# Ordering of the shared per-block softmax statistics between the vector and scalar engines in the dilated prompt attention

A Trainium2 kernel in raw Bass, reviewed for correctness before it was run.

## The reference

~~~python
import jax, jax.numpy as jnp
from jax import lax
import numpy as np
D_MODEL = 1024
BATCH = 1
SEQ = 1024
DEPTH = 2
DEC_BATCH = 8
DEC_SEQ = 1
PAST_LEN = 4096
PAGE_SIZE = 128
HEAD_DIM = 64
A_WIDTH = D_MODEL // 2
CONV_W = 3
B_HEADS = (D_MODEL // 2) // HEAD_DIM
B_KV_HEADS = 2
SWA_WINDOW = 128
C_WIDTH = D_MODEL // 2
POOL_WINDOWS = (2, 4, 8, 16)
POOL_GROUPS = len(POOL_WINDOWS)
POOL_GC = C_WIDTH // POOL_GROUPS
POOL_PAD = max(POOL_WINDOWS) - 1
D_HEADS = (D_MODEL // 2) // HEAD_DIM
DIL_PATTERNS = ((128, 1), (512, 4), (2048, 16))
DIL_MAX_WINDOW = max(w for w, _ in DIL_PATTERNS)
MEM_LEN = 256
CA_HEADS = 4
CA_HEAD_DIM = D_MODEL // CA_HEADS
FFN_HIDDEN = -(-8 * D_MODEL // (3 * 256)) * 256
N_EVEN = (DEPTH + 1) // 2
N_ODD = DEPTH // 2
EVEN_IN = 3 * A_WIDTH + (B_HEADS + 2 * B_KV_HEADS) * HEAD_DIM
EVEN_SPLITS = (A_WIDTH, 2 * A_WIDTH, 3 * A_WIDTH, 3 * A_WIDTH + B_HEADS * HEAD_DIM,
               3 * A_WIDTH + (B_HEADS + B_KV_HEADS) * HEAD_DIM)
EVEN_MIX = A_WIDTH + B_HEADS * HEAD_DIM
ODD_IN = C_WIDTH + 3 * D_HEADS * HEAD_DIM
ODD_SPLITS = (C_WIDTH, C_WIDTH + D_HEADS * HEAD_DIM, C_WIDTH + 2 * D_HEADS * HEAD_DIM)
ODD_MIX = C_WIDTH + D_HEADS * HEAD_DIM
RMS_EPS = 1e-6
NEG_INF = -1e30
kernel_name = "hybrid_conv_swa_pool_dilated_decoder_step"
def rms_norm(x, g):
    xf = x.astype(jnp.float32)
    y = xf * lax.rsqrt(jnp.mean(xf * xf, axis=-1, keepdims=True) + RMS_EPS)
    return (y * g.astype(jnp.float32)).astype(x.dtype)
def attend(q, k, v, mask):
    *lead, tq, h, dh = q.shape
    hk = k.shape[-2]
    qg = q.reshape(*lead, tq, hk, h // hk, dh)
    s = jnp.einsum("...qhgd,...khd->...hgqk", qg, k, preferred_element_type=jnp.float32) * (dh ** -0.5)
    s = jnp.where(mask[..., None, None, :, :], s, NEG_INF)
    lse = jax.nn.logsumexp(s, axis=-1)
    p = jnp.exp(s - lse[..., None]).astype(v.dtype)
    o = jnp.einsum("...hgqk,...khd->...qhgd", p, v).reshape(*lead, tq, h, dh)
    lse = jnp.swapaxes(lse.reshape(*lead, h, tq), -1, -2)
    return o, lse
def band_attn(q, k, v, window):
    bn, L, h, dh = q.shape
    blk = window
    nb = -(-L // blk)
    pad = nb * blk - L
    qb = jnp.pad(q, ((0, 0), (0, pad), (0, 0), (0, 0))).reshape(bn, nb, blk, h, dh)
    def key_blocks(a):
        a = jnp.pad(a, ((0, 0), (blk, pad), (0, 0), (0, 0))).reshape(bn, nb + 1, blk, a.shape[2], dh)
        return jnp.concatenate([a[:, :-1], a[:, 1:]], axis=2)
    kb, vb = key_blocks(k), key_blocks(v)
    ki = jnp.arange(2 * blk)
    delta = (jnp.arange(blk)[:, None] + blk) - ki[None, :]
    kabs = (jnp.arange(nb)[:, None, None] - 1) * blk + ki[None, None, :]
    mask = (delta >= 0)[None] & (delta <= window)[None] & (kabs >= 0)
    o, lse = attend(qb, kb, vb, mask)
    return o.reshape(bn, nb * blk, h, dh)[:, :L], lse.reshape(bn, nb * blk, h)[:, :L]
def apply_sinks(o, lse, sinks):
    gate = jax.nn.sigmoid(lse - sinks.astype(jnp.float32))
    return (o * gate[..., None]).astype(o.dtype)
def combine_branches(outs, lses):
    wts = jax.nn.softmax(jnp.stack(lses), axis=0)
    y = sum(wts[i][..., None] * outs[i] for i in range(len(outs)))
    return y.astype(outs[0].dtype)
def dilated_prompt(q, k, v):
    bn, L, h, dh = q.shape
    outs, lses = [], []
    for w, d in DIL_PATTERNS:
        def sub(a):
            return a.reshape(bn, L // d, d, a.shape[2], dh).transpose(0, 2, 1, 3, 4).reshape(bn * d, L // d, a.shape[2], dh)
        o, lse = band_attn(sub(q), sub(k), sub(v), w // d)
        outs.append(o.reshape(bn, d, L // d, h, dh).transpose(0, 2, 1, 3, 4).reshape(bn, L, h, dh))
        lses.append(lse.reshape(bn, d, L // d, h).transpose(0, 2, 1, 3).reshape(bn, L, h))
    return combine_branches(outs, lses)
def dilated_sample(q, k_buf, v_buf, k, v):
    bn, t, h, dh = q.shape
    nbuf = k_buf.shape[1]
    kc = jnp.concatenate([k_buf, k], axis=1)
    vc = jnp.concatenate([v_buf, v], axis=1)
    qpos = PAST_LEN + jnp.arange(t)
    outs, lses = [], []
    for w, d in DIL_PATTERNS:
        kpos = qpos[:, None] - d * jnp.arange(w // d + 1)[None, :]
        idx = jnp.clip(kpos - (PAST_LEN - nbuf), 0, nbuf + t - 1)
        o, lse = attend(q[:, :, None], kc[:, idx], vc[:, idx], (kpos >= 0)[:, None, :])
        outs.append(o[:, :, 0])
        lses.append(lse[:, :, 0])
    return combine_branches(outs, lses)
def short_conv(upad, w):
    L = upad.shape[1] - (CONV_W - 1)
    return sum(w[i] * upad[:, i:i + L] for i in range(CONV_W))
def pool_mix(upad, u, pos, pool_w, pool_scale):
    bn, L, c = u.shape
    cs = jnp.pad(jnp.cumsum(upad.astype(jnp.float32), axis=1), ((0, 0), (1, 0), (0, 0)))
    top = cs[:, POOL_PAD + 1:]
    means = []
    for g, w in enumerate(POOL_WINDOWS):
        sl = slice(g * POOL_GC, (g + 1) * POOL_GC)
        win_sum = top[:, :, sl] - cs[:, POOL_PAD + 1 - w:POOL_PAD + 1 - w + L, sl]
        cnt = jnp.minimum(pos + 1, w).astype(jnp.float32)[:, None]
        means.append(win_sum / cnt)
    dlt = (jnp.concatenate(means, axis=-1) - u.astype(jnp.float32)).astype(u.dtype)
    y = jnp.einsum("blgc,gcd->blgd", dlt.reshape(bn, L, POOL_GROUPS, POOL_GC), pool_w)
    return y.reshape(bn, L, c) * pool_scale
def even_mixer_prompt(h, w_in, conv_w, sinks, w_out):
    bn, L, _ = h.shape
    bg, cg, xa, q, k, v = jnp.split(h @ w_in, EVEN_SPLITS, axis=-1)
    u = cg * xa
    upad = jnp.concatenate([jnp.zeros((bn, CONV_W - 1, A_WIDTH), u.dtype), u], axis=1)
    ya = bg * short_conv(upad, conv_w)
    q = q.reshape(bn, L, B_HEADS, HEAD_DIM)
    k = k.reshape(bn, L, B_KV_HEADS, HEAD_DIM)
    v = v.reshape(bn, L, B_KV_HEADS, HEAD_DIM)
    o, lse = band_attn(q, k, v, SWA_WINDOW)
    yb = apply_sinks(o, lse, sinks)
    out = jnp.concatenate([ya, yb.reshape(bn, L, -1)], axis=-1) @ w_out
    keep = min(SWA_WINDOW, L)
    return out, u[:, L - (CONV_W - 1):], k[:, L - keep:], v[:, L - keep:]
def even_mixer_sample(h, conv_buf, k_buf, v_buf, w_in, conv_w, sinks, w_out):
    bn, t, _ = h.shape
    bg, cg, xa, q, k, v = jnp.split(h @ w_in, EVEN_SPLITS, axis=-1)
    upad = jnp.concatenate([conv_buf, cg * xa], axis=1)
    ya = bg * short_conv(upad, conv_w)
    q = q.reshape(bn, t, B_HEADS, HEAD_DIM)
    k = k.reshape(bn, t, B_KV_HEADS, HEAD_DIM)
    v = v.reshape(bn, t, B_KV_HEADS, HEAD_DIM)
    nbuf = k_buf.shape[1]
    kc = jnp.concatenate([k_buf, k], axis=1)
    vc = jnp.concatenate([v_buf, v], axis=1)
    qpos = PAST_LEN + jnp.arange(t)
    kpos = PAST_LEN - nbuf + jnp.arange(nbuf + t)
    delta = qpos[:, None] - kpos[None, :]
    o, lse = attend(q, kc, vc, (delta >= 0) & (delta <= SWA_WINDOW))
    yb = apply_sinks(o, lse, sinks)
    out = jnp.concatenate([ya, yb.reshape(bn, t, -1)], axis=-1) @ w_out
    return out, upad[:, -(CONV_W - 1):], k, v
def odd_mixer_prompt(h, w_in, pool_w, pool_scale, w_out):
    bn, L, _ = h.shape
    uc, q, k, v = jnp.split(h @ w_in, ODD_SPLITS, axis=-1)
    upad = jnp.concatenate([jnp.zeros((bn, POOL_PAD, C_WIDTH), uc.dtype), uc], axis=1)
    yc = pool_mix(upad, uc, jnp.arange(L), pool_w, pool_scale)
    q = q.reshape(bn, L, D_HEADS, HEAD_DIM)
    k = k.reshape(bn, L, D_HEADS, HEAD_DIM)
    v = v.reshape(bn, L, D_HEADS, HEAD_DIM)
    yd = dilated_prompt(q, k, v)
    out = jnp.concatenate([yc, yd.reshape(bn, L, -1)], axis=-1) @ w_out
    keep = min(DIL_MAX_WINDOW, L)
    return out, uc[:, L - POOL_PAD:], k[:, L - keep:], v[:, L - keep:]
def odd_mixer_sample(h, pool_buf, k_buf, v_buf, w_in, pool_w, pool_scale, w_out):
    bn, t, _ = h.shape
    uc, q, k, v = jnp.split(h @ w_in, ODD_SPLITS, axis=-1)
    upad = jnp.concatenate([pool_buf, uc], axis=1)
    yc = pool_mix(upad, uc, PAST_LEN + jnp.arange(t), pool_w, pool_scale)
    q = q.reshape(bn, t, D_HEADS, HEAD_DIM)
    k = k.reshape(bn, t, D_HEADS, HEAD_DIM)
    v = v.reshape(bn, t, D_HEADS, HEAD_DIM)
    yd = dilated_sample(q, k_buf, v_buf, k, v)
    out = jnp.concatenate([yc, yd.reshape(bn, t, -1)], axis=-1) @ w_out
    return out, upad[:, -POOL_PAD:], k, v
def memory_kv(mem, g, w_kv):
    bn, m, _ = mem.shape
    mk, mv = jnp.split(rms_norm(mem, g) @ w_kv, 2, axis=-1)
    return mk.reshape(bn, m, CA_HEADS, CA_HEAD_DIM), mv.reshape(bn, m, CA_HEADS, CA_HEAD_DIM)
def cross_attn(h, mk, mv, w_q, w_o):
    bn, L, _ = h.shape
    q = (h @ w_q).reshape(bn, L, CA_HEADS, CA_HEAD_DIM)
    o, _ = attend(q, mk, mv, jnp.ones((L, mk.shape[1]), dtype=bool))
    return o.reshape(bn, L, -1) @ w_o
def swiglu(h, w_in, w_out):
    g, u = jnp.split(h @ w_in, 2, axis=-1)
    return (jax.nn.silu(g) * u) @ w_out
def setup_inputs(seed: int = 0) -> dict:
    key = jax.random.key(seed)
    ks = iter(jax.random.split(key, 40))
    def nrm(shape, scale=1.0):
        return scale * jax.random.normal(next(ks), shape, jnp.float32)
    swa_keep = min(SWA_WINDOW, PAST_LEN)
    dil_keep = min(DIL_MAX_WINDOW, PAST_LEN)
    return {
        "x_prompt": nrm((BATCH, SEQ, D_MODEL)),
        "x_sample": nrm((DEC_BATCH, DEC_SEQ, D_MODEL)),
        "mem_prompt": nrm((BATCH, MEM_LEN, D_MODEL)),
        "cache_conv": nrm((N_EVEN, DEC_BATCH, CONV_W - 1, A_WIDTH)),
        "cache_swa_k": nrm((N_EVEN, DEC_BATCH, swa_keep, B_KV_HEADS, HEAD_DIM)),
        "cache_swa_v": nrm((N_EVEN, DEC_BATCH, swa_keep, B_KV_HEADS, HEAD_DIM)),
        "state_pool": nrm((N_ODD, DEC_BATCH, POOL_PAD, C_WIDTH)),
        "cache_dil_k": nrm((N_ODD, DEC_BATCH, dil_keep, D_HEADS, HEAD_DIM)),
        "cache_dil_v": nrm((N_ODD, DEC_BATCH, dil_keep, D_HEADS, HEAD_DIM)),
        "cache_mem_k": nrm((DEPTH, DEC_BATCH, MEM_LEN, CA_HEADS, CA_HEAD_DIM)),
        "cache_mem_v": nrm((DEPTH, DEC_BATCH, MEM_LEN, CA_HEADS, CA_HEAD_DIM)),
        "norm_mix": 1.0 + nrm((DEPTH, D_MODEL), 0.05),
        "norm_ca": 1.0 + nrm((DEPTH, D_MODEL), 0.05),
        "norm_mem": 1.0 + nrm((DEPTH, D_MODEL), 0.05),
        "norm_ffn": 1.0 + nrm((DEPTH, D_MODEL), 0.05),
        "norm_final": 1.0 + nrm((D_MODEL,), 0.05),
        "w_in_even": nrm((N_EVEN, D_MODEL, EVEN_IN), D_MODEL ** -0.5),
        "conv_w": nrm((N_EVEN, CONV_W, A_WIDTH), CONV_W ** -0.5),
        "sinks": nrm((N_EVEN, B_HEADS), 0.5),
        "w_out_even": nrm((N_EVEN, EVEN_MIX, D_MODEL), EVEN_MIX ** -0.5),
        "w_in_odd": nrm((N_ODD, D_MODEL, ODD_IN), D_MODEL ** -0.5),
        "pool_w": nrm((N_ODD, POOL_GROUPS, POOL_GC, POOL_GC), POOL_GC ** -0.5),
        "pool_scale": 1.0 + nrm((N_ODD, C_WIDTH), 0.1),
        "w_out_odd": nrm((N_ODD, ODD_MIX, D_MODEL), ODD_MIX ** -0.5),
        "w_ca_q": nrm((DEPTH, D_MODEL, CA_HEADS * CA_HEAD_DIM), D_MODEL ** -0.5),
        "w_ca_kv": nrm((DEPTH, D_MODEL, 2 * CA_HEADS * CA_HEAD_DIM), D_MODEL ** -0.5),
        "w_ca_o": nrm((DEPTH, CA_HEADS * CA_HEAD_DIM, D_MODEL), (CA_HEADS * CA_HEAD_DIM) ** -0.5),
        "w_ffn_in": nrm((DEPTH, D_MODEL, 2 * FFN_HIDDEN), D_MODEL ** -0.5),
        "w_ffn_out": nrm((DEPTH, FFN_HIDDEN, D_MODEL), FFN_HIDDEN ** -0.5),
    }
def reference(x_prompt, x_sample, mem_prompt, cache_conv, cache_swa_k, cache_swa_v, state_pool,
              cache_dil_k, cache_dil_v, cache_mem_k, cache_mem_v, norm_mix, norm_ca, norm_mem,
              norm_ffn, norm_final, w_in_even, conv_w, sinks, w_out_even, w_in_odd, pool_w,
              pool_scale, w_out_odd, w_ca_q, w_ca_kv, w_ca_o, w_ffn_in, w_ffn_out):
    xp, xs = x_prompt, x_sample
    conv_p, swak_p, swav_p, pool_p, dilk_p, dilv_p, memk_p, memv_p = [], [], [], [], [], [], [], []
    conv_s, swak_s, swav_s, pool_s, dilk_s, dilv_s = [], [], [], [], [], []
    for l in range(DEPTH):
        hp = rms_norm(xp, norm_mix[l])
        hs = rms_norm(xs, norm_mix[l])
        if l % 2 == 0:
            e = l // 2
            op, cp, kp, vp = even_mixer_prompt(hp, w_in_even[e], conv_w[e], sinks[e], w_out_even[e])
            os_, cs_, ks_, vs_ = even_mixer_sample(hs, cache_conv[e], cache_swa_k[e], cache_swa_v[e],
                                                  w_in_even[e], conv_w[e], sinks[e], w_out_even[e])
            conv_p.append(cp); swak_p.append(kp); swav_p.append(vp)
            conv_s.append(cs_); swak_s.append(ks_); swav_s.append(vs_)
        else:
            o = l // 2
            op, cp, kp, vp = odd_mixer_prompt(hp, w_in_odd[o], pool_w[o], pool_scale[o], w_out_odd[o])
            os_, cs_, ks_, vs_ = odd_mixer_sample(hs, state_pool[o], cache_dil_k[o], cache_dil_v[o],
                                                 w_in_odd[o], pool_w[o], pool_scale[o], w_out_odd[o])
            pool_p.append(cp); dilk_p.append(kp); dilv_p.append(vp)
            pool_s.append(cs_); dilk_s.append(ks_); dilv_s.append(vs_)
        xp = xp + op
        xs = xs + os_
        mk, mv = memory_kv(mem_prompt, norm_mem[l], w_ca_kv[l])
        memk_p.append(mk); memv_p.append(mv)
        xp = xp + cross_attn(rms_norm(xp, norm_ca[l]), mk, mv, w_ca_q[l], w_ca_o[l])
        xs = xs + cross_attn(rms_norm(xs, norm_ca[l]), cache_mem_k[l], cache_mem_v[l], w_ca_q[l], w_ca_o[l])
        xp = xp + swiglu(rms_norm(xp, norm_ffn[l]), w_ffn_in[l], w_ffn_out[l])
        xs = xs + swiglu(rms_norm(xs, norm_ffn[l]), w_ffn_in[l], w_ffn_out[l])
    y_prompt = rms_norm(xp, norm_final)
    y_sample = rms_norm(xs, norm_final)
    return (y_prompt, y_sample,
            jnp.stack(conv_p), jnp.stack(swak_p), jnp.stack(swav_p),
            jnp.stack(pool_p), jnp.stack(dilk_p), jnp.stack(dilv_p),
            jnp.stack(memk_p), jnp.stack(memv_p),
            jnp.stack(conv_s), jnp.stack(swak_s), jnp.stack(swav_s),
            jnp.stack(pool_s), jnp.stack(dilk_s), jnp.stack(dilv_s))
_drawn_inputs = setup_inputs
def setup_inputs(seed=0):
    import zlib
    import numpy as np
    out = dict(_drawn_inputs(seed))
    spreads = {}
    factors = {'norm_ca': 8.0, 'sinks': 8.0}
    for name, (base, spread) in spreads.items():
        noise = np.random.default_rng([zlib.crc32(name.encode()), seed]).standard_normal(out[name].shape)
        drawn = base * np.exp(spread * noise) if base else spread * noise
        out[name] = __import__('jax').numpy.asarray(drawn.astype(out[name].dtype))
    for name, factor in factors.items():
        out[name] = (out[name] * factor).astype(out[name].dtype)
    return out
~~~

## The kernel before

This version failed with a data race:

~~~text
RaceCondition: Single-core race (core 0)
WRITE(binv1_106) without proper synchronization with prior op READ(binv1_106) which is Activation instruction #799, but this WRITE is only synchronized with Activation instructions through #798.
Prior Instruction I-8936 : ACT Activation wait:S[biased]>=78 out=[dt.float32@mix1_90_set+7224:[[8256, 128], [1, 512]], dt.float32@den1_105_set+4:[[8, 128], [1, 1]]] in=[dt.float32@mix1_90_set+7224:[[8256, 128], [1, 512]], dt.float32@binv1_106_set+2:[[8, 128], [1, 1]], 0.125, 0] func=ActivationFunctionType.Exp 
Current Instruction I-11893 : DVE TensorScalarPtr wait:S[peaked]>=85 out=[dt.float32@binv1_106_set+2:[[8, 128], [1, 2]]] in=[dt.float32@peak1_104_set+4:[[8, 128], [1, 2]], -0.125] op0=AluOpType.mult reverse0=False op1=AluOpType.bypass reverse1=False apply_transpose=False is_tensor_scalar_addr=False is_scalar_tensor_tensor=False is_tensor_tensor_scan=False negate_second_output=False  update:S[biased]++1
~~~

Parts that the change does not touch are left out, as marked.

~~~python
from contextlib import ExitStack
import numpy as np
import concourse.bass as bass
from concourse import mybir
F32 = mybir.dt.float32
F32R = mybir.dt.float32r
ALU = mybir.AluOpType
ACT = mybir.ActivationFunctionType
AX_X = mybir.AxisListType.X
P = 128
D = 1024
SEQ = 1024
BATCH_S = 8
TOK = SEQ + BATCH_S
CH = D // P
TILE = TOK // 3
TILES = [(0, TILE), (TILE, 2 * TILE), (2 * TILE, TOK)]
MEM = 256
FFN = 2816
FFN_STEPS = FFN // 256
HEAD = 64
PAIRS = 4
CA_HEADS = 4
CONV_W = 3
POOL_WINDOWS = (2, 4, 8, 16)
POOL_PAD = 15
EPS = 1e-6
NEG = -1e30
DILATIONS = ((128, 1), (512, 4), (2048, 16))
QB = SEQ // P
GAINS = ["mix0", "mix1", "ca0", "ca1", "mem0", "mem1", "ffn0", "ffn1", "final"]
STASH = 22
JOBS = {"swa": [(qb, (0, 1)) for qb in reversed(range(QB))],
        "mem": [(qb, (0,)) for qb in range(QB)]}
STRIDE = {"swa": 256, "mem": 256}
RING = {"swa": 3, "mem": 2}
PIECES = [(qb, 4 * part, min(4, qb + 1 - 4 * part), part == 0, 4 * part + 4 > qb)
          for qb in reversed(range(QB)) for part in range(1 + qb // 4)]
SAMPLE_S = 8
SCORE_ORDER = list(range(SAMPLE_S)) + ["sample"] + list(range(SAMPLE_S, len(PIECES)))
TURN_ORDER = list(range(len(PIECES))) + ["sample"]
CLOSING = [k for k, piece in enumerate(PIECES) if piece[4]]
BIAS_ORDER = [k for k in SCORE_ORDER if k == "sample" or PIECES[k][4]]
DIL_KEY = {5: [("S", 0)]}
DIL_FILL = {1: [("S", 1)],
# ... lines 46 to 50 left out
DIL_DRAIN = {0: [("T", 10), ("V", 9)], 1: [("T", 11), ("V", 10)], 2: [("V", 11), ("T", "sample")], 3: [("V", "sample")],
             4: [("R", "sample")]}
def closing(k):
    return next(c for c in CLOSING if c >= k)
def tile_plan(name):
    three = lambda who: [(b, who) for b in range(3)]
# ... lines 57 to 77 left out
def job_events(n):
    return {e: n for e in ("scored", "peaked", "biased", "exped", "inverted", "normed", "turned", "turned_in",
                           "mixed", "mixed_out")} | {"drawn": 1, "redrawn": 1}
PER_TILE = {"squared": 1, "added": 1, "hi_ready": 1, "lo_ready": 1}
PER_NORM = {"zeroed": 1, "summed": 3, "rooted": 3, "rsqrted": 3}
MEM_NORM = {"mem_squared": 2, "mem_added": 3, "mem_summed": 1, "mem_rooted": 1, "mem_rsqrted": 1, "mem_hi": 2, "mem_lo": 2}
def phases():
# ... lines 85 to 87 left out
    for l in range(2):
# ... lines 89 to 93 left out
        else:
# ... lines 95 to 97 left out
            for i in range(PAIRS):
                out.append((f"att1_{i}", 1, 3 if i < PAIRS - 1 else 2,
                            {"q_spread": 1, "v_turned": 1, "v_ready": 1, "scored": n + 1, "peaked": n + 1,
                             "biased": len(BIAS_ORDER), "exped": n + 1, "summed_up": QB - 4, "inverted": QB + 1, "normed": 1,
                             "turned": n + 1, "turned_in": n + 1, "mixed": n + 1, "spread": QB, "laid": QB, "scaled": QB, "drawn": 1,
                             "redrawn": 1, "mixed_out": 1}))
        out.append((f"split{l}", 1, 0, {"hi_ready": 12, "lo_ready": 12}))
# ... lines 105 to 128 left out
PHASES = phases()
CREDIT = {"unit_split": 2, "unit_started": 1, "freed_dve": 4, "peaked": 1, "exped": 1,
          "turned": 1, "mixed_out": 1, "added": 2}
N_UNITS = sum(turns * units for _, turns, units, _ in PHASES)
# ... lines 133 to 160 left out
def first_slot(phase):
    return sum(turns * units for name, turns, units, _ in PHASES[:[p[0] for p in PHASES].index(phase)]) % 2
def freed_index(phase, p):
    plan = tile_plan(phase)
    return sum(w == plan[p][1] for _, w in plan[:p + 1])
SAMPLE_AT = {"swa": 1, "mem": 0}
# ... lines 167 to 169 left out
def order_s(kind, job):
    return scoring(kind).index(job)
def groups(kind, emptying=False):
    n, first = len(JOBS[kind]), SAMPLE_AT[kind]
# ... lines 174 to 185 left out
FILL_TILES = 9
WOVEN = {}
# ... lines 188 to 191 left out
def key_blocks(kind, job):
    qb = JOBS[kind][job][0]
    if kind == "swa":
        return max(0, qb - 1), min(2, qb + 1)
    return 0, MEM // P
def heads_view(buf, kind, job, rows=P):
# ... lines 198 to 207 left out
KV_STORES = 16 * 13
ATT0_LOADS = 16 * 5
DVE_BASE = 1
CONV_STEPS = 6
DVE_PER_TURN = CONV_STEPS
CROSS_STEP = [DVE_BASE + PAIRS * DVE_PER_TURN + 1]
POOL_STEP = CROSS_STEP[0]
ATT1_STEP = POOL_STEP + 2 + sum(g + 5 for g in range(len(POOL_WINDOWS)))
CROSS_STEP.append(ATT1_STEP + 1)
def program(nc, dram):
    ctx = ExitStack()
    with ctx:
# ... lines 220 to 257 left out
        (mix0, q0, k0, v0, vnat0, vnew0, qd0, ps0, smask0, drawn0, mask0, ks0, vs0, conv_u, cgate, conv_t, stash,
         cur, sink8, rs2) = over(
            ("mix0", [P, CH, TOK], F32), ("q0", [P, TOK], F32), ("k0", [P, TOK], F32), ("v0", [P, TOK], F32),
            ("vnat0", [P, QB, P], F32), ("vnew0", [BATCH_S, P], F32), ("qd0", [P, BATCH_S, 32], F32),
            ("ps0", [P, 129], F32), ("smask0", [P, 129], F32), ("drawn0", [P, 256], F32),
            ("mask0", [P, 256], F32), ("ks0", [P, BATCH_S, 128], F32), ("vs0", [P, BATCH_S, 1, P], F32),
# ... lines 264 to 269 left out
        (mix1, q1, k1, v1, vnat1, vnew1, qd1, p1_ring, pt1, ps1, smask1, drawn1, mask1, kv_slot1, peak1, den1,
         binv1) = over(
            ("mix1", [P, CH, TOK], F32), ("q1", [P, TOK], F32), ("k1", [P, TOK], F32), ("v1", [P, TOK], F32),
            ("vnat1", [P, QB, P], F32), ("vnew1", [BATCH_S, P], F32), ("qd1", [P, BATCH_S, 32], F32),
            ("p1_ring", [P, 2, 1024], F32), ("pt1", [P, 1024], F32), ("ps1", [P, 385], F32), ("smask1", [P, 385], F32), ("drawn1", [P, 256], F32),
            ("mask1", [P, 1024], F32), ("kv_slot1", [P, BATCH_S * 384], F32), ("peak1", [P, 8], F32), ("den1", [P, 8], F32),
# ... lines 276 to 303 left out
        lin3 = ctx.enter_context(nc.psum_tensor("linear", [P, 3 * 512], F32))
        lin = [lin3[:, 512 * i:512 * i + 512] for i in range(3)]
        ps_s = ctx.enter_context(nc.psum_tensor("ps_scores", [P, 1024], F32))
        ps_t = ctx.enter_context(nc.psum_tensor("ps_turned", [P, 1024], F32))
        ps_o = ctx.enter_context(nc.psum_tensor("ps_mixed", [P, 512], F32))
# ... lines 309 to 313 left out
        sem = {n: ctx.enter_context(nc.semaphore(n)) for n in names}
        gate_sem = {n: ctx.enter_context(nc.semaphore(f"passed_{n}")) for n in ("pe", "act", "dve", "pool")}
        dve_step = ctx.enter_context(nc.semaphore("dve_step"))
        landed = [ctx.enter_context(nc.semaphore(f"unit_landed{i}")) for i in range(2)]
        loads = {n: ctx.enter_context(nc.semaphore(f"load_{n}")) for n in
                 ("x00", "x01", "x1", "x2", "consts", "att0", "pool1", "att1", "mem0", "mem1", "k_slot", "v_slot", "mask1")}
        consts_set = ctx.enter_context(nc.semaphore("consts_set"))
        pool_hi = ctx.enter_context(nc.semaphore("unit_hi"))
        stored = {n: ctx.enter_context(nc.semaphore(f"stored_{n}")) for n in ("k", "v", "u", "y", "past")}
# ... lines 323 to 325 left out
        INTO = {}
        for l in range(2):
            INTO |= {f"out{l}": (GAINS.index(f"ca{l}"), g_hi, g_lo), f"caout{l}": (GAINS.index(f"ffn{l}"), h_hi, h_lo),
                     f"into_mix{l}": (GAINS.index(f"mix{l}"), h_hi, h_lo)}
        INTO["into_final"] = (GAINS.index("final"), None, None)
        @block.sync
        def _(sp):
# ... lines 333 to 365 left out
        def _(pe):
# ... lines 367 to 406 left out
            def turn_values(phase, turn, k, v, n, new):
                pe.wait_ge(sem[n[0]], n[1])
                pe.wait_ge(sem["mixed_out"], at("mixed_out", *new))
                for b in range(QB):
                    pe.transpose(ps_t[:, P * b:P * b + P], v[:, P * b:P * b + P], ident[:])
                pe.transpose(ps_o[0:BATCH_S, 0:P], v[:, SEQ:TOK], ident[:]).then_inc(sem["v_turned"], 1)
            def attention_step(phase, turn, kind, q, k, vnat, vnew, qd, p, pt, ps, ks, vs, drawn, emptied, part=0, slots=None, turn_v=None):
                n = len(JOBS[kind])
                jobs_before = part * (n + 1)
                freed = "exped" if kind == "mem" else "peaked"
                def step(what, job):
                    s, t = jobs_before + order_s(kind, job), jobs_before + order_t(job, n)
                    if what == "S":
# ... lines 420 to 445 left out
                        else:
                            kb, nb = key_blocks(kind, job)
                            qb, heads = JOBS[kind][job]
                            for u, h in enumerate(heads):
                                r = HEAD * h
                                for o in range(0, nb * P, 512):
                                    w = min(512, nb * P - o)
                                    mm = pe.matmul(scores[u][:, o:o + w], q[r:r + HEAD, P * qb:P * qb + P],
                                                   k[r:r + HEAD, P * kb + o:P * kb + o + w], start=True, stop=True)
                        mm.then_inc(sem["scored"], 1)
# ... lines 456 to 634 left out
            def dilated(i):
# ... lines 636 to 638 left out
                def score(k):
                    pe.wait_ge(sem["peaked"], at("peaked", ph, 0, SCORE_ORDER.index(k)))
                    if k == "sample":
                        pe.wait_ge(sem["q_spread"], at("q_spread", ph, 0, 1))
# ... lines 643 to 648 left out
                    else:
                        qb, kb, nb, _, _ = PIECES[k]
                        pe.wait_ge(sem["freed_dve"], at("freed_dve", ph, 0, 5 if k == 0 else 6))
                        for h in range(2):
                            r = HEAD * h
                            mm = pe.matmul(ps_s[:, 512 * h:512 * h + P * nb], q1[r:r + HEAD, P * qb:P * qb + P],
                                           k1[r:r + HEAD, P * kb:P * kb + P * nb], start=True, stop=True)
                    mm.then_inc(sem["scored"], 1)
                def turn(k):
                    pe.wait_ge(sem["exped"], at("exped", ph, 0, SCORE_ORDER.index(k) + 1))
                    pe.wait_ge(sem["turned_in"], at("turned_in", ph, 0, TURN_ORDER.index(k)))
                    if k == 0:
                        pe.wait_ge(sem["v_ready"], at("v_ready", ph, 0, 1))
# ... lines 662 to 672 left out
                def mix(k):
                    pe.wait_ge(sem["turned_in"], at("turned_in", ph, 0, TURN_ORDER.index(k) + 1))
                    if k == "sample":
                        pe.wait_ge(sem["scaled"], at("scaled", ph, 0, QB))
                        pe.wait_ge(loads["v_slot"], 16 * (5 + i))
                        row = lambda m, b: P * m + 32 * (b % 4)
# ... lines 679 to 684 left out
                        return
                    qb, kb, nb, opens, closes = PIECES[k]
                    if opens:
                        pe.wait_ge(sem["scaled"], at("scaled", ph, 0, QB - 1 - qb))
                    for m in range(nb):
                        for h in range(2):
# ... lines 691 to 695 left out
                    if closes:
                        pe.wait_ge(sem["inverted"], at("inverted", ph, 0, BIAS_ORDER.index(k) + 1))
                        c = 2 * (qb % 2)
                        for h in range(2):
                            r = HEAD * h
# ... lines 701 to 752 left out
        def _(act):
# ... lines 754 to 787 left out
            def values_in(vnat, vnew, phase, turn, k):
                act.wait_ge(sem["v_turned"], at("v_turned", phase, turn, k + 1))
                copy(vnat[:, :, :], ps_t[:, 0:1024].rearrange("p (b d) -> p b d", b=QB))
                copy(vnew[:, :], ps_o[0:BATCH_S, 0:P]).then_inc(sem["v_ready"], 1)
            def attention(phase, turn, kind, mix, chunk, p, pt, ps, drawn, part=0, values=None, turned_v=None, store=None):
# ... lines 793 to 797 left out
                for g, group in enumerate(groups(kind, emptying=True)):
                    if store and g == len(JOBS[kind]):
                        store()
                    for what, job in group:
                        s, t = before + order_s(kind, job), before + order_t(job, n)
                        o = order_s(kind, job) % 2
                        if what == "S":
# ... lines 805 to 809 left out
                            for u, h in enumerate(heads):
# ... lines 811 to 821 left out
                                mm = act.activation(dst, src, ACT.Exp, scale=scale, bias=bias[0:m, c:c + 1],
                                                    accum_out=den[0:m, c:c + 1])
                            mm.then_inc(sem["exped"], 1)
                            if job == "sample" and values is not None:
                                slot, src_v = values
# ... lines 827 to 856 left out
                        else:
# ... lines 858 to 862 left out
                            else:
                                qb, heads = JOBS[kind][job]
                                r, r_end = HEAD * heads[0], HEAD * (heads[-1] + 1)
                                mm = copy(mix[r:r_end, bass.ds(chunk, 1), P * qb:P * qb + P],
                                          ps_o[r:r_end, 0:P].rearrange("p (a n) -> p a n", a=1))
                            mm.then_inc(sem["mixed_out"], 1)
# ... lines 869 to 945 left out
            def out_and_memory(l, mix):
# ... lines 947 to 951 left out
                act.wait_ge(loads[f"mem{l}"], 16)
                g = GAINS.index(f"mem{l}")
                def mem_squares(half):
                    act.activation(ps_s[:, :].rearrange("p (c n) -> p c n", c=4), mem_raw[:, 4 * half:4 * half + 4, :],
# ... lines 956 to 993 left out
            def dilated(i):
                ph = f"att1_{i}"
                def exponential(k):
                    act.wait_ge(sem["biased"], at("biased", ph, 0, BIAS_ORDER.index(k if k == "sample" else closing(k)) + 1))
                    if k == "sample":
                        act.activation(ps1[:, :], ps1[:, :], ACT.Exp, scale=1.0 / 8.0, bias=bias[:, 0:1], accum_out=den[:, 0:1]
                                       ).then_inc(sem["exped"], 1)
                        load_slot(i, "dil_v", "v_slot")
                        return
                    qb, kb, nb, opens, _ = PIECES[k]
                    for h in range(2):
                        piece = p1[i][k % 3][:, 512 * h:512 * h + P * nb]
                        c, d = 2 * (qb % 2) + h, 4 * (qb % 2) + (0 if opens else 2) + h
                        mm = act.activation(piece, piece, ACT.Exp, scale=1.0 / 8.0, bias=bias1[:, c:c + 1],
                                            accum_out=den1[:, d:d + 1])
                    mm.then_inc(sem["exped"], 1)
                def step(what, k):
                    past_waits()
                    if what == "S":
                        if SCORE_ORDER.index(k):
                            exponential(SCORE_ORDER[SCORE_ORDER.index(k) - 1])
                        if k == 9 and i < PAIRS - 1:
                            act.wait_ge(sem["freed_dve"], at("freed_dve", ph, 0, 9))
                            act.dma_start(dram["dil_v_out"][i + 1], v1[:, :]).then_inc(stored["v"], 16)
                    elif what == "T":
                        act.wait_ge(sem["mixed"], at("mixed", ph, 0, TURN_ORDER.index(k)))
                        act.wait_ge(sem["turned"], at("turned", ph, 0, TURN_ORDER.index(k) + 1))
                        if k == "sample":
                            copy(pt1[:, 0:384], ps_t[:, 0:384])
# ... lines 1023 to 1028 left out
                        if k == 9:
                            exponential(SCORE_ORDER[-1])
                    elif what == "V" and k == "sample":
                        act.wait_ge(sem["mixed"], at("mixed", ph, 0, len(PIECES) + 1))
# ... lines 1033 to 1077 left out
        def _(dve):
# ... lines 1079 to 1126 left out
            def attention_ops(phase, turn, kind, p, ps, mask, smask, part=0):
# ... lines 1128 to 1161 left out
                def normalise(job):
# ... lines 1163 to 1165 left out
                    c = slice(2 * o, 2 * o + len(heads))
                    dve.wait_ge(sem["exped"], at("exped", phase, turn, s + 1))
                    total = den
                    if kind == "swa":
# ... lines 1170 to 1313 left out
                bias_of, normalise = attention_ops("att0", i, "swa", p0, ps0, mask0, smask0)
                past = lambda r: cur[:, 3 + 8 * r:11 + 8 * r]
                jobs = scoring("swa")
                scored = 0
                for position in range(2 * FILL_TILES + 1):
                    f = position // 2 - 1
                    t = f % 3
                    a, b = TILES[t]
                    if position == 14:
                        dve.scalar_tensor_tensor(conv_t[:, :], conv_u[:, 2:2 + TOK], cur[:, 2:3], conv_t[:, :], ALU.mult, ALU.add
                                                 ).then_inc(dve_step, 1)
                        step(5)
                        dve.tensor_tensor(conv_t[:, :], conv_t[:, :], rs[:, :], ALU.mult).then_inc(dve_step, 1)
                        step(6)
                    if position % 2 == 0 and 0 <= f < 3:
                        empty("att0", i, 3 + t, cgate[:, a:b], rs2[:, a:b])
                    elif position % 2 == 0 and 3 <= f < 6:
                        if t == 0:
                            dve.wait_ge(stored["u"], 16 * i + 16)
                        dve.wait_ge(sem["freed_dve"], at("freed_dve", "att0", i, 3 + t + 1))
                        empty("att0", i, 6 + t, conv_u[:, 2 + a:2 + b], cgate[:, a:b])
                    elif position % 2 == 0 and f >= 6:
                        empty("att0", i, 9 + t, flat(mix0[:, bass.ds(i, 1), a:b]), conv_t[:, a:b])
                    for what, job in WOVEN.get(position, ()):
                        if what == "S":
                            bias_of(job)
                            if scored:
                                normalise(jobs[scored - 1])
                            scored += 1
                    if position == 13:
                        normalise(jobs[-1])
                    if position == 12:
                        dve.wait_ge(sem["freed_dve"], at("freed_dve", "att0", i, 9))
                        dve.tensor_scalar(conv_t[:, 0:SEQ], conv_u[:, 0:SEQ], cur[:, 0:1], None, ALU.mult)
                        dve.tensor_scalar(conv_t[:, SEQ:TOK], past(0), cur[:, 0:1], None, ALU.mult).then_inc(dve_step, 1)
                        step(3)
                    if position == 13:
                        dve.scalar_tensor_tensor(conv_t[:, 0:SEQ], conv_u[:, 1:SEQ + 1], cur[:, 1:2], conv_t[:, 0:SEQ],
                                                 ALU.mult, ALU.add)
                        dve.scalar_tensor_tensor(conv_t[:, SEQ:TOK], past(1), cur[:, 1:2], conv_t[:, SEQ:TOK], ALU.mult, ALU.add
                                                 ).then_inc(dve_step, 1)
                        step(4)
            def out_and_memory(l, mix):
                ph = f"norm_ca{l}"
                dve.wait_ge(sem["mixed_out"], at("mixed_out", f"split{l}"))
                zero(ph)
                split(f"split{l}", mix, h_hi, h_lo)
                g = GAINS.index(f"mem{l}")
                for half, dst in enumerate((mem_sum[:], mem_half[:])):
                    dve.wait_ge(sem["mem_squared"], at("mem_squared", ph, 0, half + 1))
                    dve.tensor_reduce(dst, ps_s[:, :].rearrange("p (c n) -> p n c", c=4), AX_X, ALU.add
                                      ).then_inc(sem["mem_added"], 1)
                    dve.wait_ge(sem["mem_hi"], at("mem_hi", ph, 0, half + 1))
                    for c in range(4 * half, 4 * half + 4):
                        op = dve.scalar_tensor_tensor(mem_lo[:, c, :], mem_raw[:, c, :], gains[:, g, c:c + 1],
                                                      mem_hi[:, c, :].bitcast(F32), ALU.mult, ALU.subtract)
                    op.then_inc(sem["mem_lo"], 1)
                dve.wait_ge(sem["mem_added"], at("mem_added", ph, 0, 2))
                dve.tensor_tensor(mem_sum[:], mem_sum[:], mem_half[:], ALU.add).then_inc(sem["mem_added"], 1)
                linear_out(f"out{l}")
                inverse(ph)
                dve.wait_ge(sem["mem_rooted"], at("mem_rooted", ph, 0, 1))
                dve.reciprocal(mem_rs[:], mem_rs[:]).then_inc(sem["mem_rsqrted"], 1)
                dve.wait_ge(sem["mem_rsqrted"], at("mem_rsqrted", ph, 0, 1))
            out_and_memory(0, mix0)
            cross(0)
            ffn(0)
            dve.wait_ge(loads["pool1"], 64)
            steps[0] = POOL_STEP
            def chained(op):
                steps[0] += 1
                op.then_inc(dve_step, 1)
                dve.wait_ge(dve_step, steps[0])
            chained(dve.memset(pool_u[:, 0:POOL_PAD], 0.0))
            for g, w in enumerate(POOL_WINDOWS):
                if g:
                    dve.wait_ge(sem["delta_ready"], at("delta_ready", "pool1", 0, g))
                    dve.wait_ge(stored["u"], 16 * (PAIRS + g + 1))
                for t, (a, b) in enumerate(TILES):
                    empty("pool1", 0, 3 * g + t, pool_u[:, POOL_PAD + a:POOL_PAD + b], rs[:, a:b])
                dve.wait_ge(sem["freed_dve"], at("freed_dve", "pool1", 0, 3 * g + 3))
                if g >= 2:
                    dve.wait_ge(sem["pooled"], at("pooled", "pool1", 0, 3 * (g - 1)))
                src, n, have = pool_u, POOL_PAD + SEQ, 1
                for dst in (pool_a, pool_b, pool_a, pool_b)[:g + 1]:
                    n -= have
                    chained(dve.tensor_tensor(dst[:, 0:n], src[:, have:have + n], src[:, 0:n], ALU.add))
                    src, have = dst, 2 * have
                win = src[:, 16 - w:16 - w + SEQ]
                d = pool_d[:, g % 2, :]
                u = pool_u[:, POOL_PAD:]
                head = pool_s[:, :, :].rearrange("p a b -> p (a b)")
                dve.scalar_tensor_tensor(d[:, 16:SEQ], win[:, 16:SEQ], 1.0 / w, u[:, 16:SEQ], ALU.mult, ALU.subtract)
                chained(dve.tensor_tensor(head, win[:, 0:16], pool_rcp[:, g, :], ALU.mult))
                chained(dve.tensor_tensor(d[:, 0:16], head, u[:, 0:16], ALU.subtract))
                chained(dve.tensor_reduce(pool_s[:, 0, :], pool_hist[:, g, :, 16 - w:15], AX_X, ALU.add))
                chained(dve.tensor_tensor(pool_s[:, 1, :], pool_s[:, 0, :], u[:, SEQ:TOK], ALU.add))
                dve.scalar_tensor_tensor(d[:, SEQ:TOK], pool_s[:, 1, :], 1.0 / w, u[:, SEQ:TOK], ALU.mult, ALU.subtract
                                         ).then_inc(sem["delta_ready"], 1)
            dve.wait_ge(sem["pooled_out"], at("pooled_out", "pool1", 0, 12))
            dve.wait_ge(sem["delta_ready"], at("delta_ready", "pool1", 0, 4))
            chained(dve.memset(qd1[:], 0.0))
            assert steps[0] == ATT1_STEP
            dve.wait_ge(loads["att1"], 32)
            for t, (a, b) in enumerate(TILES):
                empty("att1pre", 0, t, v1[:, a:b], rs[:, a:b])
            def dilated(i):
                ph = f"att1_{i}"
                def peaks(k):
                    n = SCORE_ORDER.index(k)
                    dve.wait_ge(sem["scored"], at("scored", ph, 0, n + 1))
                    past_waits()
                    if k == "sample":
                        dve.tensor_tensor_reduce(ps1[:, :], ps_s[:, 0:385], smask1[:, :], 1.0, NEG, ALU.add, ALU.max, peak[:, 0:1]
                                                 ).then_inc(sem["peaked"], 1)
                        dve.wait_ge(sem["peaked"], at("peaked", ph, 0, n + 1))
                        dve.tensor_scalar(bias[:, 0:1], peak[:, 0:1], -1.0 / 8.0, None, ALU.mult).then_inc(sem["biased"], 1)
                        return
                    qb, kb, nb, opens, closes = PIECES[k]
                    dve.wait_ge(sem["turned"], at("turned", ph, 0, max(0, k - 2)))
                    if not opens:
                        dve.wait_ge(sem["peaked"], at("peaked", ph, 0, n))
                    m = 1024 - P * (qb + 1 - kb)
                    for h in range(2):
                        c = 4 * (qb % 2) + h
                        op = dve.tensor_tensor_reduce(p1[i][k % 3][:, 512 * h:512 * h + P * nb], ps_s[:, 512 * h:512 * h + P * nb],
                                                      mask1[:, m:m + P * nb], 1.0, NEG if opens else peak1[:, c:c + 1],
                                                      ALU.add, ALU.max, peak1[:, c:c + 1] if opens else peak1[:, c + 2:c + 3])
                    op.then_inc(sem["peaked"], 1)
                    if closes:
                        dve.wait_ge(sem["peaked"], at("peaked", ph, 0, n + 1))
                        c = 4 * (qb % 2) + (0 if opens else 2)
                        dve.tensor_scalar(bias1[:, 2 * (qb % 2):2 * (qb % 2) + 2], peak1[:, c:c + 2], -1.0 / 8.0, None, ALU.mult
                                          ).then_inc(sem["biased"], 1)
                def invert(k):
                    dve.wait_ge(sem["exped"], at("exped", ph, 0, SCORE_ORDER.index(k) + 1))
                    n = BIAS_ORDER.index(k)
                    if k == "sample":
                        dve.reciprocal(inv[:, 0:1], den[:, 0:1]).then_inc(sem["inverted"], 1)
                        dve.wait_ge(sem["inverted"], at("inverted", ph, 0, n + 1))
                        dve.tensor_scalar(sel["dil"][:], token_mask[:], ps1[:, 384:385], inv[:, 0:1], ALU.mult, ALU.mult)
                        dve.tensor_scalar(ps1[:, 0:384], ps1[:, 0:384], inv[:, 0:1], None, ALU.mult).then_inc(sem["normed"], 1)
                        return
                    qb, _, _, opens, _ = PIECES[k]
                    c = 4 * (qb % 2)
                    if not opens:
                        dve.tensor_tensor(den1[:, c:c + 2], den1[:, c:c + 2], den1[:, c + 2:c + 4], ALU.add
                                          ).then_inc(sem["summed_up"], 1)
                        dve.wait_ge(sem["summed_up"], at("summed_up", ph, 0, QB - qb))
                    dve.reciprocal(inv1[:, 2 * (qb % 2):2 * (qb % 2) + 2], den1[:, c:c + 2]).then_inc(sem["inverted"], 1)
                def scale(k):
                    qb = PIECES[k][0]
                    dve.wait_ge(sem["spread"], at("spread", ph, 0, QB - qb))
                    out = mix1[:, 4 + i, P * qb:P * qb + P]
                    dve.tensor_copy(out, ps_o[:, P:2 * P]).then_inc(sem["laid"], 1)
                    dve.wait_ge(sem["laid"], at("laid", ph, 0, QB - qb))
                    dve.tensor_tensor(out, ps_o[:, 0:P], out, ALU.mult).then_inc(sem["scaled"], 1)
                def step(what, k):
                    if what == "S":
                        peaks(k)
                    elif what == "T" and k != "sample" and PIECES[k][4]:
                        invert(k)
                    elif what == "V" and k != "sample" and PIECES[k][4]:
                        scale(k)
                    if (what, k) == ("S", 9):
                        invert("sample")
                return step
            last = None
            for i in range(PAIRS):
                ph = f"att1_{i}"
                step = dilated(i)
                def woven(table, position, do):
                    for what, k in table.get(position, ()) if do else ():
                        do(what, k)
                woven(DIL_DRAIN, 0, last)
                for position in range(1, 7):
                    if position % 2 == 0:
                        t = position // 2 - 1
                        a, b = TILES[t]
                        empty(ph, 0, t, q1[:, a:b], rs[:, a:b])
                    woven(DIL_DRAIN, position, last)
                spread(q1, qd1, ph, 0, 0, at("freed_dve", ph, 0, 3))
                dve.wait_ge(stored["k"], 16 * (5 + i))
                for position in range(1, 7):
                    if position % 2 == 0:
                        t = position // 2 - 1
                        a, b = TILES[t]
                        empty(ph, 0, 3 + t, k1[:, a:b], rs[:, a:b])
                    woven(DIL_KEY, position, step)
                if i < PAIRS - 1:
                    dve.wait_ge(sem["v_turned"], at("v_turned", ph, 0, 1))
                    dve.wait_ge(stored["v"], 16 * (6 + i))
                for position in range(1, 7):
                    if position % 2 == 0 and i < PAIRS - 1:
                        t = position // 2 - 1
                        a, b = TILES[t]
                        empty(ph, 0, 6 + t, v1[:, a:b], rs[:, a:b])
                    woven(DIL_FILL, position, step)
                last = step
            for position in range(5):
                woven(DIL_DRAIN, position, last)
            out_and_memory(1, mix1)
            cross(1)
            ffn(1)
            g = INTO["into_final"][0]
            for t, (a, b) in enumerate(TILES):
                for c in range(CH):
                    op = dve.scalar_tensor_tensor(answer[:, c, a:b], x[:, c, a:b], gains[:, g, c:c + 1], rs[:, a:b],
                                                  ALU.mult, ALU.mult)
                    if c % 4 == 3:
                        op.then_inc(sem["answered"], 1)
def unit_list(i):
    def into(w, cols):
        return np.ascontiguousarray(w[:, cols].reshape(CH, P, P).transpose(1, 0, 2).reshape(P, D))
    def block(w, n):
        return into(w, slice(P * n, P * n + P))
    units = []
    pair_cols = [np.r_[HEAD * c:HEAD * c + HEAD, HEAD * (4 + c):HEAD * (4 + c) + HEAD] for c in range(PAIRS)]
    for l in range(2):
        if l == 0:
            w = i["w_in_even"][0]
            b0, c0, x0, q0, k0, v0 = 0, 512, 1024, 1536, 2048, 2176
            units += [block(w[:, k0:], 0), block(w[:, v0:], 0)]
            for c in range(PAIRS):
                units += [into(w, q0 + pair_cols[c]), block(w[:, c0:], c), block(w[:, x0:], c), block(w[:, b0:], c)]
            wo = i["w_out_even"][0]
            wo = np.concatenate([wo[:512]] + [wo[512 + pair_cols[c]] for c in range(PAIRS)])
        else:
            w = i["w_in_odd"][0]
            units += [block(w, g) for g in range(4)]
            units.append(block(w[:, 1536:], 0))
            for c in range(PAIRS):
                units += [block(w[:, 512:], c), block(w[:, 1024:], c)]
                if c < PAIRS - 1:
                    units.append(block(w[:, 1536:], c + 1))
            wo = i["w_out_odd"][0]
        units += [block(wo, n) for n in range(CH)]
        wkv, wq = i["w_ca_kv"][l], i["w_ca_q"][l]
        for h in range(CA_HEADS):
            wk, wv = wkv[:, :D], wkv[:, D:]
            units += [block(w, 2 * h + c) for w, c in ((wk, 0), (wq, 0), (wk, 1), (wv, 0), (wq, 1), (wv, 1))]
        units += [block(i["w_ca_o"][l], n) for n in range(CH)]
        wi, wo = i["w_ffn_in"][l], i["w_ffn_out"][l]
        units.append(block(wi, 0))
        for s in range(FFN_STEPS):
            units += [block(wi[:, FFN:], 2 * s), block(wi, 2 * s + 1), block(wi[:, FFN:], 2 * s + 1)]
            if s < FFN_STEPS - 1:
                units.append(block(wi, 2 * s + 2))
            rows = wo[256 * s:256 * s + 256].reshape(2, P, 2, 512)
            for half in range(2):
                units.append(np.ascontiguousarray(rows[:, :, half].transpose(1, 0, 2).reshape(P, D)))
    return np.stack(units)
def masks():
    def table(f, width):
        delta = (width - P) + np.arange(P)[:, None] - np.arange(width)[None, :]
        return f(delta).astype(np.float32)
    def window(delta):
        return np.where((delta >= 0) & (delta <= P), 0.0, NEG)
    def dilated(delta):
        n = sum(((delta >= 0) & (delta <= w) & (delta % d == 0)).astype(int) for w, d in DILATIONS)
        return np.where(n > 0, 8.0 * np.log(np.maximum(n, 1)), NEG)
# ... lines 1575 to 1618 left out
OUTS = {"y": (P, CH, TOK), "conv_past": (BATCH_S, 512), "pool_past": (BATCH_S, 14, 512), "swa_k_out": (P, P + BATCH_S),
        "swa_v_out": (P, P + BATCH_S), "conv_out": (PAIRS, P, 10), "pool_out": (4, P, 23), "dil_k_out": (PAIRS, P, TOK),
        "dil_v_out": (PAIRS, P, TOK), "mem_k": (2, CA_HEADS, P, 2, MEM), "mem_v": (2, CA_HEADS, P, 2, MEM)}
def kernel(**inputs):
# ... lines 1623 to 1626 left out
    dram = {n: nc.dram_tensor(f"in_{n}", a.shape, F32, kind="ExternalInput").ap() for n, a in arrays.items()}
    dram |= {n: nc.dram_tensor(f"out_{n}", s, F32, kind="ExternalOutput").ap() for n, s in OUTS.items()}
# ... lines 1629 to 1646 left out
~~~

## The change

The dilated attention keeps its softmax statistics in two alternating sets of columns, chosen by `qb % 2`. The bias columns of one query block are therefore used again two blocks later. The change makes the vector engine wait, before it writes a block's bias, until the scalar engine has finished the last exponential that reads the old bias in those columns. This closes the reported write-after-read race on `bias1` and leaves the rest of the schedule alone.

~~~diff
--- before.py
+++ after.py
@@ -1440,8 +1440,10 @@
                                                       mask1[:, m:m + P * nb], 1.0, NEG if opens else peak1[:, c:c + 1],
                                                       ALU.add, ALU.max, peak1[:, c:c + 1] if opens else peak1[:, c + 2:c + 3])
                     op.then_inc(sem["peaked"], 1)
                     if closes:
+                        if qb + 2 < QB:
+                            dve.wait_ge(sem["exped"], at("exped", ph, 0, SCORE_ORDER.index(CLOSING[QB - 3 - qb]) + 1))
                         dve.wait_ge(sem["peaked"], at("peaked", ph, 0, n + 1))
                         c = 4 * (qb % 2) + (0 if opens else 2)
                         dve.tensor_scalar(bias1[:, 2 * (qb % 2):2 * (qb % 2) + 2], peak1[:, c:c + 2], -1.0 / 8.0, None, ALU.mult
                                           ).then_inc(sem["biased"], 1)
~~~

## The check

The check is the build for the chip, then a run in the instruction-level simulator with its race detector on. The run must end, and the outputs must be finite and agree with the reference within bounds. The ways it can end:

A. it passes
B. a data race: two accesses to the same memory (SBUF, PSUM or DRAM) that nothing orders, a PSUM bank conflict among them
C. a semaphore race: a wait that different increments can meet, or an increment or clear that is not ordered with a wait and can change what the wait sees
D. deadlock or hang: instructions wait on each other for ever, whether the build finds the cycle, the simulator stops, or the run times out
E. NaN or inf turns up in an output or on the way
F. wrong values: finite, but they differ from the reference by more than the check allows
G. a read of memory that was never written or still holds another tile's data, or an access out of bounds
H. the build refuses the kernel: no space, an operand or instruction that the hardware rules do not allow, or a check of the builder such as low-precision accumulation
I. the chip stops the program with an error

## The review, before the run

**Index of the new wait.** `CLOSING` is [1, 3, 5, 7, 8, 9, 10, 11] for qb 7 down to 0, so `CLOSING[QB - 3 - qb]` is the closing piece of qb+2. For qb = 5 it is piece 1, and for qb = 0 it is piece 9. `SCORE_ORDER.index(...) + 1` allows for "sample" at place 8, and `exped` is incremented in `SCORE_ORDER`. The index and the count are right.

**`bias1` across pairs.** Blocks 7 and 6 get no new wait. Before `S 1` of the next pair, DVE has run `T 10` and `T 11` from `DIL_DRAIN`, and those `invert` calls wait for `exped` of pieces 10 and 11. Safe.

**Deadlock.** ACT runs the exponential of piece j at its step for the next scored piece.
- The new waits are k=5 on exp 1, 7 on 3, 8 on 5, 9 on 7, 10 on 8 and 11 on 9. Each exponential lies at an earlier S step of ACT and needs a bias that DVE has already written.
- PE `score` waits for `peaked`, which is incremented before the new wait.
- One place needs the hidden table. ACT at `S 9` waits for `freed_dve` 9, and DVE's ninth empty opens fill position 6. `S 11` must therefore not come before that position. This is likely so.

**`peak1`.** DVE alone reads and writes it, with `peaked` waits for read-after-write. Safe.

**`inv1`.** `invert` of qb overwrites the columns of qb+2. DVE has already run `scale` of qb+2, which waits for `spread`. From the visible drain, V 8 precedes T 10 and V 9 precedes T 11. Safe there.

**`p1` ring.** `turned` at `max(0, k - 2)` covers three buffers. Safe.

**`den1`, the least trusted place.** It has the same two-set reuse as `bias1`. ACT writes it through `accum_out=den1[:, d:d + 1]`, and DVE reads it in `dve.reciprocal(inv1[...], den1[:, c:c + 2])`. Before writing, `exponential` waits only for `biased` of its own block. That orders it after `invert` of qb+2 only if DVE runs that `invert` before the bias operation of qb.

The reported race settles part of the order. The counts 78 and 85 place it in pair 0: exp of piece 8 against the bias of piece 10. `invert(8)` begins by waiting for `exped` through piece 8. Had DVE run `T 8` before `S 10`, that race could not exist. So on DVE `T 8` follows the bias of piece 10.

- Piece 10 (qb 1): ACT writes `den1` columns 4 and 5, after `biased` of piece 10.
- `invert(8)` (qb 3): DVE reads `den1[:, 4:6]`, after that same increment.
- ACT runs exp 10 at `S 11`. Through PE `mix(8)`, an `inverted` of piece 8 can reach ACT no earlier than `mixed` >= 9, which ACT waits for at `T 9`. `T 9` comes after `S 11`, because exp 11 is issued there and `exped` must stay in order.

Nothing visible orders these two accesses.

The same gap follows for piece 11. ACT runs exp 11 at `T 9` and writes `den1` columns 0 and 1. `invert(9)` reads `den1[:, 0:2]` at DVE's `T 9`, after `S 11`. ACT's waits there are `mixed` 9, `turned` 10 and `biased` of piece 11, and none implies `inverted` of piece 9.

The two-piece blocks are protected: exp 4 and exp 6 wait for the bias of pieces 5 and 7, well after the older inverts.

The added wait orders ACT's reads before DVE's bias write. It does nothing for DVE's reads before ACT's accumulator write. The Trainium skill's architecture overview says engines synchronise only through semaphores, so a usual timing gap is no protection. The old run stopped at the bias of piece 10, and exp 10 waits for that bias, so the `den1` conflict could not yet have appeared.

**Remaining doubt.** `past_waits` and a few ACT lines in the `T` step are hidden and could hold a wait. Numerics, shapes and initialisation are unchanged by the edit.

A 8%, B 84%, C 1%, D 4%, E 0.5%, F 1.5%, G 0.5%, H 0.3%, I 0.2%

Forecast: B

## The result

The version failed with a data race.

~~~text
RaceCondition: Single-core race (core 0)
WRITE(den1_105) without proper synchronization with prior op READ(den1_105) which is DVE instruction #1566, but this WRITE is only synchronized with DVE instructions through #1565.
Prior Instruction I-11900 : DVE Reciprocal wait:S[exped]>=83 out=[dt.float32@binv1_106_set+6:[[8, 128], [1, 2]]] in=[dt.float32@den1_105_set+4:[[8, 128], [1, 2]]]  update:S[inverted]++1
Current Instruction I-8951 : ACT Activation wait:S[biased]>=80 out=[dt.float32@p1_ring_97_set+1024:[[2048, 128], [1, 256]], dt.float32@den1_105_set+4:[[8, 128], [1, 1]]] in=[dt.float32@p1_ring_97_set+1024:[[2048, 128], [1, 256]], dt.float32@binv1_106_set+2:[[8, 128], [1, 1]], 0.125, 0] func=ActivationFunctionType.Exp 
~~~

## The repair

A later version passed the same check. Against the failing version:

~~~diff
--- before.py
+++ after.py
@@ -995,18 +995,20 @@
                 ph = f"att1_{i}"
                 def exponential(k):
                     act.wait_ge(sem["biased"], at("biased", ph, 0, BIAS_ORDER.index(k if k == "sample" else closing(k)) + 1))
                     if k == "sample":
                         act.activation(ps1[:, :], ps1[:, :], ACT.Exp, scale=1.0 / 8.0, bias=bias[:, 0:1], accum_out=den[:, 0:1]
                                        ).then_inc(sem["exped"], 1)
                         load_slot(i, "dil_v", "v_slot")
                         return
                     qb, kb, nb, opens, _ = PIECES[k]
+                    if opens and qb + 2 < QB:
+                        act.wait_ge(sem["inverted"], at("inverted", ph, 0, BIAS_ORDER.index(CLOSING[QB - 3 - qb]) + 1))
                     for h in range(2):
                         piece = p1[i][k % 3][:, 512 * h:512 * h + P * nb]
                         c, d = 2 * (qb % 2) + h, 4 * (qb % 2) + (0 if opens else 2) + h
                         mm = act.activation(piece, piece, ACT.Exp, scale=1.0 / 8.0, bias=bias1[:, c:c + 1],
                                             accum_out=den1[:, d:d + 1])
                     mm.then_inc(sem["exped"], 1)
                 def step(what, k):
                     past_waits()
                     if what == "S":
~~~

## Why

**Which instructions they are.** The first tool message gives the bases. The wait `biased>=78` belongs to piece 8, sixth in `BIAS_ORDER`, so the base is 72. Four turns of nine in each of the two earlier attention phases also make 72, so this is pair 0.

In the new message the write waits for `biased>=80`, the eighth place, which is piece 10 (qb 1). Its output is 256 wide (nb = 2). It uses bias column 2 and accumulates into `den1` column 4. This is the first head of `exponential(10)`.

The read waits for `exped>=83`. The base is 72 plus `"exped": 1` in `CREDIT`, so 83 is the tenth increment, which belongs to piece 8 (qb 3). It is the reciprocal in `invert(8)`, reading `den1[:, 4:6]`.

**The fault.** `den1` keeps two column sets chosen by `4 * (qb % 2)`, so qb 3 and qb 1 share columns 4 and 5. ACT writes them through `accum_out=den1[:, d:d + 1]`, and DVE reads them in `dve.reciprocal(inv1[...], den1[:, c:c + 2])`.

In the failing version, the only visible wait in `exponential` before that write is on `biased` of its own block. On DVE the bias of piece 10 is written at step S 10. The reciprocal of piece 8 comes later, at T 8. The first failure shows this order: had `invert(8)` run earlier, its `exped` wait would have ordered the bias write after exp 8.

The message is therefore exact. ACT's write is synchronised through #1565, and the read is #1566. That #1565 is the bias operation of piece 10 fits, but its opcode is not shown.

The wait added on DVE orders ACT's bias reads before DVE's bias write. It does nothing for DVE's `den1` read against ACT's `den1` write.

**The repair.** The added `act.wait_ge(sem["inverted"], ...)` makes ACT wait for the reciprocal of qb+2. For piece 10, `CLOSING[4]` is 8 and `BIAS_ORDER.index(8) + 1` is 6: the sixth `inverted` of the pair, which that reciprocal itself increments. This is a cure, because the read is complete before the accumulator write may start.

The test `opens` is enough. A block's later piece runs after its opening piece on ACT, so it is covered too. The test `qb + 2 < QB` leaves out blocks 7 and 6. Their older users are in the previous pair, where DVE drains T 10 and T 11 before the next S 0.

The repair adds no other line. The earlier `exped` wait on DVE stays and is still needed, since the bias write precedes `invert(8)` on DVE. If T 9 also follows S 11 on DVE, as the order of the exponentials requires on ACT, exp 11 conflicts with `invert(9)` on columns 0 and 1; the table that would show it is not printed. The repair covers that pair, but the failing run stopped before showing it (not run).

**Not settled.** The full step tables are left out, so whether pieces 4, 6, 8 and 9 needed the new wait cannot be read off. No race was reported on them before this one.

## On a chip

It could do harm: the Trainium skill's architecture overview says the engines run in parallel and synchronise only through semaphores, and the code has none that holds ACT's write behind this read. If ACT finished first, query block 3 would be divided by block 1's sums, giving wrong finite values with no error. In the run the read came first, so how often a chip would lose the race is not shown.

## The review in hindsight

The review was right and named the exact pair of instructions. The deciding step used the earlier failure as evidence about a table that is not printed: "Had DVE run `T 8` before `S 10`, that race could not exist. So on DVE `T 8` follows the bias of piece 10." It had already picked out `den1` by its two-set reuse and reduced the question to whether DVE runs the older `invert` before the new bias operation; the earlier failure answered that. It also noted that the old run stopped before this conflict could appear.

One flaw lies in the list of safe cases. "The two-piece blocks are protected: exp 4 and exp 6 wait for the bias of pieces 5 and 7, well after the older inverts." The places of T 1 and T 3 on DVE are not printed, so this was asserted rather than shown, and exp 8 and exp 9 were not discussed as writers of `den1`. The forecast did not depend on them.

## What to carry to other kernels

When a race is reported on one of several buffers that alternate by the same parity, list every buffer with that reuse and check each in both directions between the engines. A wait that orders one engine's read before the other's write does not by itself order the opposite pair. A race message can also reveal the order of steps on an engine, where the other order would have ruled the race out, and that order can be used to test the neighbouring buffers. A detector that stops at its first finding says nothing about accesses that come later.
